# Deeper buffering and a later split in the norm stage's scale, shift and high/low pipeline, with the bias-row scratch moved

A Trainium2 kernel in raw Bass, reviewed for correctness before it was run.

## The reference

~~~python
import math
import jax, jax.numpy as jnp
from jax import lax
import numpy as np
D_MODEL = 1024
BATCH = 1
SEQ = 128
DEPTH = 2
DEC_BATCH = 1
DEC_SEQ = 512
PAST_LEN = 128
GRID_W = 64
HEAD_DIM = 64
GQA_HEADS = 8
GQA_KV_HEADS = 2
GQA_GROUP = GQA_HEADS // GQA_KV_HEADS
GLA_HEADS = 4
GLA_DK = 64
GLA_DV = 128
GLA_RANK = 16
GLA_TAU = 16.0
GLA_CHUNK = 64
DIFF_HEADS = 4
DIFF_DV = 2 * HEAD_DIM
N_BRANCH = 3
BRANCH_W = 512
FFN_HIDDEN = ((8 * D_MODEL + 3 * 256 - 1) // (3 * 256)) * 256
ROPE_THETA = 10000.0
Q_BLOCK = 128
EPS = 1e-6
SPLIT_SIZES = (
    GQA_HEADS * HEAD_DIM, GQA_KV_HEADS * HEAD_DIM, GQA_KV_HEADS * HEAD_DIM,
    GLA_HEADS * GLA_DK, GLA_HEADS * GLA_DK, GLA_HEADS * GLA_DV, 2 * GLA_RANK, GLA_HEADS * GLA_DV,
    DIFF_HEADS * 2 * HEAD_DIM, DIFF_HEADS * 2 * HEAD_DIM, DIFF_HEADS * DIFF_DV,
    N_BRANCH * D_MODEL,
)
N_IN = sum(SPLIT_SIZES)
kernel_name = 'hybrid_diffusion_gqa_gla_diffattn_step'
def rms_norm(x, g):
    x32 = x.astype(jnp.float32)
    y = x32 * lax.rsqrt(jnp.mean(x32 * x32, axis=-1, keepdims=True) + EPS)
    return (y * g.astype(jnp.float32)).astype(x.dtype)
def split_columns(z):
    points, acc = [], 0
    for s in SPLIT_SIZES[:-1]:
        acc += s
        points.append(acc)
    return jnp.split(z, points, axis=-1)
def axial_rope_angles(n_tokens):
    n_rows = n_tokens // GRID_W
    row = jnp.repeat(jnp.arange(n_rows, dtype=jnp.float32), GRID_W)
    col = jnp.tile(jnp.arange(GRID_W, dtype=jnp.float32), n_rows)
    n_freq = HEAD_DIM // 4
    freqs = ROPE_THETA ** (-jnp.arange(n_freq, dtype=jnp.float32) / n_freq)
    return row[:, None] * freqs, col[:, None] * freqs
def rope_half(x, ang):
    ang = ang.reshape((1, ang.shape[0]) + (1,) * (x.ndim - 3) + (ang.shape[-1],))
    cos, sin = jnp.cos(ang), jnp.sin(ang)
    x1, x2 = jnp.split(x, 2, axis=-1)
    return jnp.concatenate([x1 * cos - x2 * sin, x2 * cos + x1 * sin], axis=-1)
def apply_axial_rope(x, angles):
    ang_row, ang_col = angles
    x32 = x.astype(jnp.float32)
    half = HEAD_DIM // 2
    out = jnp.concatenate([rope_half(x32[..., :half], ang_row), rope_half(x32[..., half:], ang_col)], axis=-1)
    return out.astype(x.dtype)
def sweep_query_blocks(fn, q):
    b, n = q.shape[:2]
    nb = n // Q_BLOCK
    blocks = jnp.moveaxis(q.reshape((b, nb, Q_BLOCK) + q.shape[2:]), 1, 0)
    out = lax.map(fn, blocks)
    return jnp.moveaxis(out, 0, 1).reshape((b, n) + out.shape[3:])
def gqa_block(q, k, v):
    s = jnp.einsum('bqkgd,bskd->bkgqs', q, k).astype(jnp.float32) * (HEAD_DIM ** -0.5)
    p = jax.nn.softmax(s, axis=-1).astype(v.dtype)
    return jnp.einsum('bkgqs,bskd->bqkgd', p, v)
def diff_block(q, k, v, lam):
    s = jnp.einsum('bqhmd,bshmd->bhmqs', q, k).astype(jnp.float32) * (HEAD_DIM ** -0.5)
    p = jax.nn.softmax(s, axis=-1)
    p = p[:, :, 0] - lam * p[:, :, 1]
    return jnp.einsum('bhqs,bshe->bqhe', p.astype(v.dtype), v)
def gla_chunked(q, k, v, log_a, s0):
    b, n, h, dk = q.shape
    dv = v.shape[-1]
    nc = n // GLA_CHUNK
    f32 = jnp.float32
    q = q.astype(f32).reshape(b, nc, GLA_CHUNK, h, dk)
    k = k.astype(f32).reshape(b, nc, GLA_CHUNK, h, dk)
    v = v.astype(f32).reshape(b, nc, GLA_CHUNK, h, dv)
    cum = jnp.cumsum(log_a.astype(f32).reshape(b, nc, GLA_CHUNK, h, dk), axis=2)
    last = cum[:, :, -1]
    q_dec = q * jnp.exp(cum)
    k_inv = k * jnp.exp(-cum)
    k_to_end = k * jnp.exp(last[:, :, None] - cum)
    mask = jnp.tril(jnp.ones((GLA_CHUNK, GLA_CHUNK), dtype=bool))
    a = jnp.where(mask, jnp.einsum('bcihd,bcjhd->bchij', q_dec, k_inv), 0.0)
    o_intra = jnp.einsum('bchij,bcjhe->bcihe', a, v)
    ds = jnp.einsum('bcjhd,bcjhe->bchde', k_to_end, v)
    def step(s, inp):
        decay, d = inp
        return decay[..., None] * s + d, s
    s_final, s_prev = lax.scan(step, s0.astype(f32), (jnp.moveaxis(jnp.exp(last), 1, 0), jnp.moveaxis(ds, 1, 0)))
    s_prev = jnp.moveaxis(s_prev, 0, 1)
    o_inter = jnp.einsum('bcihd,bchde->bcihe', q_dec, s_prev)
    return (o_intra + o_inter).reshape(b, n, h, dv), s_final
def gla_bidirectional(q, k, v, log_a, s0):
    o_f, s_f = gla_chunked(q, k, v, log_a[:, :, 0], s0[:, 0])
    flip = lambda t: jnp.flip(t, axis=1)
    o_b, s_b = gla_chunked(flip(q), flip(k), flip(v), flip(log_a[:, :, 1]), s0[:, 1])
    return o_f + flip(o_b), jnp.stack([s_f, s_b], axis=1)
def token_mixers(h, p, l, angles, ctx):
    b, n = h.shape[:2]
    (gq, gk, gv, lq, lk, lv, lr, lgo, dq, dk, dv, merge) = split_columns(h @ p['w_in'][l])
    gq = rms_norm(gq.reshape(b, n, GQA_HEADS, HEAD_DIM), p['gqa_q_norm'][l])
    gk = rms_norm(gk.reshape(b, n, GQA_KV_HEADS, HEAD_DIM), p['gqa_k_norm'][l])
    gv = gv.reshape(b, n, GQA_KV_HEADS, HEAD_DIM)
    dq = rms_norm(dq.reshape(b, n, DIFF_HEADS, 2, HEAD_DIM), p['diff_q_norm'][l])
    dk = rms_norm(dk.reshape(b, n, DIFF_HEADS, 2, HEAD_DIM), p['diff_k_norm'][l])
    dv = dv.reshape(b, n, DIFF_HEADS, DIFF_DV)
    if angles is not None:
        gq, gk = apply_axial_rope(gq, angles), apply_axial_rope(gk, angles)
        dq, dk = apply_axial_rope(dq, angles), apply_axial_rope(dk, angles)
    if ctx is None:
        gk_all, gv_all, dk_all, dv_all = gk, gv, dk, dv
        s0 = jnp.zeros((b, 2, GLA_HEADS, GLA_DK, GLA_DV), jnp.float32)
    else:
        c_gk, c_gv, c_state, c_dk, c_dv = ctx
        gk_all = jnp.concatenate([gk, c_gk.astype(gk.dtype)], axis=1)
        gv_all = jnp.concatenate([gv, c_gv.astype(gv.dtype)], axis=1)
        dk_all = jnp.concatenate([dk, c_dk.astype(dk.dtype)], axis=1)
        dv_all = jnp.concatenate([dv, c_dv.astype(dv.dtype)], axis=1)
        s0 = c_state
    gqa_out = sweep_query_blocks(lambda qb: gqa_block(qb, gk_all, gv_all),
                                 gq.reshape(b, n, GQA_KV_HEADS, GQA_GROUP, HEAD_DIM)).reshape(b, n, BRANCH_W)
    lq = lq.reshape(b, n, GLA_HEADS, GLA_DK) * (GLA_DK ** -0.5)
    lk = lk.reshape(b, n, GLA_HEADS, GLA_DK)
    lv = lv.reshape(b, n, GLA_HEADS, GLA_DV)
    z = jnp.einsum('bnzr,zrf->bnzf', lr.reshape(b, n, 2, GLA_RANK), p['gla_alpha_up'][l]) + p['gla_alpha_bias'][l]
    log_a = (jax.nn.log_sigmoid(z.astype(jnp.float32)) / GLA_TAU).reshape(b, n, 2, GLA_HEADS, GLA_DK)
    o_gla, s_new = gla_bidirectional(lq, lk, lv, log_a, s0)
    gla_out = rms_norm(o_gla.astype(h.dtype), p['gla_out_norm'][l]) * jax.nn.silu(lgo.reshape(b, n, GLA_HEADS, GLA_DV))
    gla_out = gla_out.reshape(b, n, BRANCH_W)
    lam_init = 0.8 - 0.6 * math.exp(-0.3 * l)
    lp = p['diff_lambda'][l].astype(jnp.float32)
    lam = jnp.exp(jnp.sum(lp[0] * lp[1])) - jnp.exp(jnp.sum(lp[2] * lp[3])) + lam_init
    d_out = sweep_query_blocks(lambda qb: diff_block(qb, dk_all, dv_all, lam), dq)
    diff_out = (rms_norm(d_out, p['diff_sub_norm'][l]) * (1.0 - lam_init)).reshape(b, n, BRANCH_W)
    outs = jnp.stack([gqa_out, gla_out, diff_out], axis=2)
    y = jnp.einsum('bnie,ied->bnid', outs, p['w_branch'][l])
    gates = jax.nn.sigmoid(merge.reshape(b, n, N_BRANCH, D_MODEL))
    mixed = jnp.sum(gates * y, axis=2) @ p['w_out'][l]
    return mixed, (gk, gv, s_new.astype(h.dtype), dk, dv)
def layer(x, cond, p, l, angles, ctx):
    mod = jax.nn.silu(cond) @ p['w_mod'][l] + p['b_mod'][l]
    sh1, sc1, g1, sh2, sc2, g2 = jnp.split(mod, 6, axis=-1)
    h = rms_norm(x, p['norm1'][l]) * (1.0 + sc1) + sh1
    mixed, ctx_out = token_mixers(h, p, l, angles, ctx)
    x = x + g1 * mixed
    h = rms_norm(x, p['norm2'][l]) * (1.0 + sc2) + sh2
    a, u = jnp.split(h @ p['w_ffn_in'][l], 2, axis=-1)
    x = x + g2 * ((jax.nn.silu(a) * u) @ p['w_ffn_out'][l])
    return x, ctx_out
def setup_inputs(seed: int = 0) -> dict:
    key = jax.random.key(seed)
    ks = jax.random.split(key, 32)
    nrm = lambda k, shape, s=1.0: jax.random.normal(k, shape, jnp.float32) * s
    gain = lambda k, shape: 1.0 + 0.02 * jax.random.normal(k, shape, jnp.float32)
    return {
        'x_prompt': nrm(ks[0], (BATCH, SEQ, D_MODEL)),
        'x_sample': nrm(ks[1], (DEC_BATCH, DEC_SEQ, D_MODEL)),
        'c': nrm(ks[2], (DEC_BATCH, D_MODEL)),
        'cache_gqa_k': nrm(ks[3], (DEC_BATCH, DEPTH, PAST_LEN, GQA_KV_HEADS, HEAD_DIM)),
        'cache_gqa_v': nrm(ks[4], (DEC_BATCH, DEPTH, PAST_LEN, GQA_KV_HEADS, HEAD_DIM)),
        'state_gla': nrm(ks[5], (DEC_BATCH, DEPTH, 2, GLA_HEADS, GLA_DK, GLA_DV)),
        'cache_diff_k': nrm(ks[6], (DEC_BATCH, DEPTH, PAST_LEN, DIFF_HEADS, 2, HEAD_DIM)),
        'cache_diff_v': nrm(ks[7], (DEC_BATCH, DEPTH, PAST_LEN, DIFF_HEADS, DIFF_DV)),
        'c_ctx': nrm(ks[8], (D_MODEL,)),
        'w_mod': nrm(ks[9], (DEPTH, D_MODEL, 6 * D_MODEL), 0.5 * D_MODEL ** -0.5),
        'b_mod': nrm(ks[10], (DEPTH, 6 * D_MODEL), 0.01),
        'norm1': gain(ks[11], (DEPTH, D_MODEL)),
        'norm2': gain(ks[12], (DEPTH, D_MODEL)),
        'w_in': nrm(ks[13], (DEPTH, D_MODEL, N_IN), D_MODEL ** -0.5),
        'gqa_q_norm': gain(ks[14], (DEPTH, HEAD_DIM)),
        'gqa_k_norm': gain(ks[15], (DEPTH, HEAD_DIM)),
        'gla_alpha_up': nrm(ks[16], (DEPTH, 2, GLA_RANK, GLA_HEADS * GLA_DK), GLA_RANK ** -0.5),
        'gla_alpha_bias': nrm(ks[17], (DEPTH, 2, GLA_HEADS * GLA_DK), 0.1),
        'gla_out_norm': gain(ks[18], (DEPTH, GLA_DV)),
        'diff_q_norm': gain(ks[19], (DEPTH, HEAD_DIM)),
        'diff_k_norm': gain(ks[20], (DEPTH, HEAD_DIM)),
        'diff_lambda': nrm(ks[21], (DEPTH, 4, HEAD_DIM), 0.1),
        'diff_sub_norm': gain(ks[22], (DEPTH, DIFF_DV)),
        'w_branch': nrm(ks[23], (DEPTH, N_BRANCH, BRANCH_W, D_MODEL), BRANCH_W ** -0.5),
        'w_out': nrm(ks[24], (DEPTH, D_MODEL, D_MODEL), D_MODEL ** -0.5),
        'w_ffn_in': nrm(ks[25], (DEPTH, D_MODEL, 2 * FFN_HIDDEN), D_MODEL ** -0.5),
        'w_ffn_out': nrm(ks[26], (DEPTH, FFN_HIDDEN, D_MODEL), FFN_HIDDEN ** -0.5),
    }
def reference(x_prompt, x_sample, c, cache_gqa_k, cache_gqa_v, state_gla, cache_diff_k, cache_diff_v,
              c_ctx, w_mod, b_mod, norm1, norm2, w_in, gqa_q_norm, gqa_k_norm, gla_alpha_up, gla_alpha_bias,
              gla_out_norm, diff_q_norm, diff_k_norm, diff_lambda, diff_sub_norm, w_branch, w_out,
              w_ffn_in, w_ffn_out):
    p = {
        'w_mod': w_mod, 'b_mod': b_mod, 'norm1': norm1, 'norm2': norm2, 'w_in': w_in,
        'gqa_q_norm': gqa_q_norm, 'gqa_k_norm': gqa_k_norm, 'gla_alpha_up': gla_alpha_up,
        'gla_alpha_bias': gla_alpha_bias, 'gla_out_norm': gla_out_norm, 'diff_q_norm': diff_q_norm,
        'diff_k_norm': diff_k_norm, 'diff_lambda': diff_lambda, 'diff_sub_norm': diff_sub_norm,
        'w_branch': w_branch, 'w_out': w_out, 'w_ffn_in': w_ffn_in, 'w_ffn_out': w_ffn_out,
    }
    y_prompt = x_prompt
    cond_ctx = c_ctx[None, None, :]
    ctx_tensors = []
    for l in range(DEPTH):
        y_prompt, ctx_t = layer(y_prompt, cond_ctx, p, l, None, None)
        ctx_tensors.append(ctx_t)
    new_gqa_k = jnp.stack([t[0] for t in ctx_tensors], axis=1)
    new_gqa_v = jnp.stack([t[1] for t in ctx_tensors], axis=1)
    new_state_gla = jnp.stack([t[2] for t in ctx_tensors], axis=1)
    new_diff_k = jnp.stack([t[3] for t in ctx_tensors], axis=1)
    new_diff_v = jnp.stack([t[4] for t in ctx_tensors], axis=1)
    angles = axial_rope_angles(x_sample.shape[1])
    y_sample = x_sample
    cond_lat = c[:, None, :]
    for l in range(DEPTH):
        ctx = (cache_gqa_k[:, l], cache_gqa_v[:, l], state_gla[:, l], cache_diff_k[:, l], cache_diff_v[:, l])
        y_sample, _ = layer(y_sample, cond_lat, p, l, angles, ctx)
    return (y_prompt, y_sample, new_gqa_k, new_gqa_v, new_state_gla, new_diff_k, new_diff_v)
_drawn_inputs = setup_inputs
def setup_inputs(seed=0):
    import zlib
    import numpy as np
    out = dict(_drawn_inputs(seed))
    spreads = {}
    factors = {'cache_gqa_k': 8.0,
     'cache_gqa_v': 7.8,
     'state_gla': 8.0,
     'norm2': 6.828,
     'gqa_q_norm': 8.0,
     'gqa_k_norm': 7.666,
     'gla_out_norm': 22.955,
     'diff_q_norm': 8.0,
     'diff_k_norm': 2.916,
     'diff_lambda': 3.588,
     'diff_sub_norm': 30.863,
     'cache_diff_k': 8.0,
     'cache_diff_v': 8.0}
    for name, (base, spread) in spreads.items():
        noise = np.random.default_rng([zlib.crc32(name.encode()), seed]).standard_normal(out[name].shape)
        drawn = base * np.exp(spread * noise) if base else spread * noise
        out[name] = __import__('jax').numpy.asarray(drawn.astype(out[name].dtype))
    for name, factor in factors.items():
        out[name] = (out[name] * factor).astype(out[name].dtype)
    return out
~~~

## The kernel before

This version passed the check below.

Parts that the change does not touch are left out, as marked.

~~~python
import math
from contextlib import ExitStack, contextmanager
import numpy as np
import concourse.bass as bass
from concourse import mybir
F32 = mybir.dt.float32
F32R = mybir.dt.float32r
I32 = mybir.dt.int32
ACT = mybir.ActivationFunctionType
ALU = mybir.AluOpType
AX = mybir.AxisListType
ds = bass.ds
P = 128
D = 1024
KT = D // P
DEPTH = 2
SEQ, DEC, PAST = 128, 512, 128
TT = (SEQ + DEC) // P
CTX = TT - 1
HALF = 320
TILE_AT = [0, 128, 384, 512, 256]
T = 2 * HALF
HD = 64
BW = 512
RANK = 16
TAU = 16.0
CH = 64
NCH = T // CH
FF = 2816
FT = FF // P
EPS = 1e-6
SLAB = 2048
W256 = 256
C_GQ, C_GK, C_GV, C_LQ, C_LK, C_LV, C_LR, C_LGO, C_DQ, C_DK, C_DV, C_MG = (
    0, 512, 640, 768, 1024, 1280, 1792, 1824, 2336, 2848, 3360, 3872)
K_ID, K_ONE, K_LAM = 0, 128, 258
K_COLS = 264
G_MF, G_MB, G_CM, G_COLS = 0, 128, 256, 256 + T
RING = 10
ROW_BANK = [0, 1, 2, 3, 4, 5, 6, 7, 0, 1]
ROW_BACK = [2, 2, 10, 10, 10, 10, 10, 10, 8, 8]
class Signal:
    def __init__(self, sem):
        self.sem, self.base, self.local = sem, 0, 0
    def step(self, ins, by=1):
        ins.then_inc(self.sem, by)
        self.local += by
        return self.sem, self.base + self.local
# ... lines 49 to 57 left out
    for k, (s, n) in per_round.items():
        s.base, s.local = began[k] + (stop - start) * n, 0
def tok(buf, tt):
    return buf[:, TILE_AT[tt]:TILE_AT[tt] + P]
def chunk_pos(idx):
    return TILE_AT[idx // 2] // CH + idx % 2
def segments(buf):
    step = buf.ap[-1][0]
    assert step == 1
    lat = bass.AP(buf.tensor, buf.offset, [list(buf.ap[0]), [384, 2], [1, 256]])
    return lat, buf[:, 256:384].rearrange("p (h c) -> p h c", h=2)
def psum_segments(ps, pair):
    base = ps[:, 2 * pair, :]
    return [bass.AP(base.tensor, base.offset + at, [list(base.ap[0]), [step, 2], [1, n]])
            for at, step, n in ((0, 576, 256), (256, 256, CH))]
class Stages:
    def __init__(self, nc, ctx):
        self.nc, self.ctx, self.sems = nc, ctx, {}
        at = self.at
        self.xT = at("xT", [P, KT, T], 0)
        self.hH = at("hH", [P, KT, T], 20480, F32R)
        self.hL = at("hL", [P, KT, T], 40960, F32R)
        self.raw = at("raw", [P, 2, SLAB], 61440)
        self.wH = at("wH", [P, 2, SLAB], 77824, F32R)
        self.wL = at("wL", [P, 2, SLAB], 94208, F32R)
        x0, x1 = 110592, 110592 + 61440
        small = [x1 + 30720]
        def place(name, shape):
            t = at(name, shape, small[0])
            small[0] += -(-4 * int(np.prod(shape[1:])) // 32) * 32
            return t
        self.cst = place("cst", [P, K_COLS])
        self.sc = place("sc", [P, KT, 2])
        self.mod = place("mod", [P, 48, 2])
        self.aff = place("aff", [P, 2, KT, 2])
        self.nw = place("nw", [P, 2, KT])
        self.nlam = place("nlam", [P, 4])
        self.lp = place("lp", [P, 4 * HD])
        self.gains = place("gains", [P, 4, HD])
        self.subn = place("subn", [P, P])
        self.lpw = place("lpw", [P, 2, HD])
        self.mb = place("mb", [P, 48])
        self.sml = place("sml", [P, 160])
        self.modw = [at(f"modw{j}", [P, KT, W256], 61440 + (0, 8192, 32768, 40960)[j]) for j in range(4)]
        self.mrow = at("mrow", [2, 4, 512], 77824 + 8192)
        self.mbr = at("mbr", [48, P], x0 + 20480)
        self.sq = at("sq", [P, 2, T], x0)
        self.std = at("std", [P, T], x0 + 5120)
        self.rstd = at("rstd", [P, T], x0 + 7680)
        self.xn = at("xn", [P, 2, T], x0 + 10240)
        self.hf = at("hf", [P, 2, T], x0 + 15360)
        self.xrow = at("xrow", [P, 2, D], x0)
        self.lv = at("lv", [P, TT, BW], x0)
        self.lg = at("lg", [P, TT, BW], x0 + 10240)
        self.lT = at("lT", [P, 5, T], x0 + 20480)
        g = x0 + 33280
        self.g_min, self.g_abs, self.g_sp, self.g_la, self.g_cum, self.g_eq, self.g_ek = [
            at(name, [P, T], g + 2560 * n)
            for n, name in enumerate(("g_min", "g_abs", "g_sp", "g_la", "g_cum", "g_eq", "g_ek"))]
        g = x1
        self.g_qd = at("g_qd", [P, T], x0 + 33280 + 17920)
        self.g_ki = at("g_ki", [P, T], x0 + 33280 + 20480)
        self.g_ke = at("g_ke", [P, T], x0 + 33280 + 23040)
        self.g_ker = at("g_ker", [P, TT, P], g)
        self.g_s = at("g_s", [P, NCH, P], g + 2560)
        self.g_sf = at("g_sf", [P, P], g + 7680)
        self.g_am = at("g_am", [P, 2, 2, 2, P], g + 8192)
        self.g_au = at("g_au", [32, 2, 256], g + 12288)
        self.g_cst = at("g_cst", [P, G_COLS], g + 14336)
        self.g_on = at("g_on", [P, P], g + 17920)
        self.g_ab = at("g_ab", [P, 2, 2], g + 18432)
        self.g_dec = at("g_dec", [P, NCH], g + 18464)
        self.g_st = at("g_st", [P, 80], g + 18528)
        self.g_sq = place("g_sq", [P, 2, P])
        self.rq = at("rq", [P, 8, TT, P], x1)
        self.glr = at("glr", [P, TT, BW], x1 + 20480)
        self.kv = at("kv", [P, 11, TT + 1, P], x0)
        a = x0 + 33792
        self.r_sq = at("r_sq", [P, 2 * T], a)
        self.r_t = at("r_t", [P, 2 * T], a + 5120)
        self.r_c = at("r_c", [P, 4, TT, HD], a + 10240)
        self.r_s = at("r_s", [P, 4, TT, HD], a + 15360)
        self.r_tab = at("r_tab", [P, 2, TT, HD], a + 20480)
        self.r_st = at("r_st", [P, 4, 20], a + 23040)
        self.e = at("e", [P, 4, T], a)
        self.eT = at("eT", [P, 2, TT, P], a + 10240)
        self.a_st = at("a_st", [P, 32, 8], a + 15360)
        self.o_sq = at("o_sq", [P, 2, 2, P], a + 16384)
        self.a_q = at("a_q", [P, 4, 16], a + 18432)
        self.oH = at("oH", [P, 12, T], x0, F32R)
        self.oL = at("oL", [P, 12, T], x0 + 30720, F32R)
        self.mix = at("mix", [P, KT, T], x1)
        self.gate = at("gate", [P, 2, T], x1 + 20480)
        self.gy = at("gy", [P, 2, T], x1 + 25600)
        self.gH = at("gH", [P, 12, T], x0, F32R)
        self.gL = at("gL", [P, 12, T], x0 + 30720, F32R)
# ... lines 154 to 156 left out
        self.ps = ctx.enter_context(nc.psum_tensor("ps", [P, 8, 512], F32))
    def at(self, name, shape, offset, dt=F32):
        return self.nc.alloc_sbuf_tensor_at(name, shape, dt, offset=16512 + offset)
    def sem(self, name):
        if name not in self.sems:
            self.sems[name] = self.ctx.enter_context(self.nc.semaphore(name))
# ... lines 163 to 174 left out
def high_part(nc, m, act, slot, loaded, used=None):
    act.wait_ge(m.sem(f"slab_loaded{slot}"), loaded)
    if used is not None:
        act.wait_ge(*used)
    nc.scalar.activation(m.wH[:, slot, :], m.raw[:, slot, :], ACT.Copy).then_inc(m.sem("high_ready"), 1)
def low_part(nc, m, dve, s, slot):
    dve.wait_ge(m.sem("high_ready"), s + 1)
    nc.vector.tensor_tensor(m.wL[:, slot, :], m.raw[:, slot, :], m.wH[:, slot, :].bitcast(F32),
                            ALU.subtract).then_inc(m.sem("low_ready"), 1)
def next_load(sp, m, nxt, j, *free):
    if free:
# ... lines 186 to 190 left out
def next_high(nc, m, act, nxt, *used):
    act.wait_ge(m.sem("next_loaded0"), nxt[2])
    if used:
        act.wait_ge(m.sem(used[0]), used[1])
    nc.scalar.activation(m.wH[:, 0, 0:nxt[0]], m.raw[:, 0, 0:nxt[0]], ACT.Copy).then_inc(m.sem("next_high"), 1)
def next_low(engine, m, eng, nxt):
    eng.wait_ge(m.sem("next_high"), 1)
    engine.tensor_tensor(m.wL[:, 0, 0:nxt[0]], m.raw[:, 0, 0:nxt[0]], m.wH[:, 0, 0:nxt[0]].bitcast(F32),
                            ALU.subtract).then_inc(m.sem("next_low"), 1)
def took_loads(sp, m, by=16):
    for slot in range(2):
# ... lines 202 to 239 left out
def first_stage(nc, m, d):
    with m.block() as block:
# ... lines 242 to 270 left out
        def _(dve):
            for tt in range(TT):
                dve.wait_ge(m.sem("row_turned"), tt + 1)
                b = 2 * (tt % 4)
                src = m.ps[:, b:b + 2, :].rearrange("p b (k c) -> p (b k) c", k=4)
                nc.vector.tensor_copy(m.xT[:, :, TILE_AT[tt]:TILE_AT[tt] + P], src).then_inc(m.sem("copied"), 1)
def load_mod(sp, m, d, L, s):
    sp.dma_start(m.modw[s % 4][:, :, :], k_tiles(d["w_mod"], L, s * W256, W256)).then_inc(m.sem(f"mod_loaded{s % 4}"), 16)
# ... lines 279 to 300 left out
def norm(nc, m, d, L, which, nxt):
    shift = (0, 24)[which]
    first = which == 0
    with m.block() as block:
# ... lines 305 to 309 left out
                        sp.wait_ge(m.sem("slab_used"), s - 3)
                    load_mod(sp, m, d, L, s)
            for j in range(2):
                next_load(sp, m, nxt, j, *(("slab_used", 5 + j) if first else ()))
            next_loaded(sp, m, nxt)
        @block.gpsimd
        def _(pool):
            next_low(nc.gpsimd, m, pool, nxt)
        @block.scalar
        def _(act):
            if first:
                small = m.sem("small_params")
                act.dma_start(m.mbr[:, :], d["b_mod"][ds(L, 1), :].rearrange("a (t c) -> (a t) c", c=P)
                              ).then_inc(m.sem("bias_rows"), 16)
                act.dma_start(m.lp[:, :], d["diff_lambda"][ds(L, 1), :, :].rearrange("a b c -> (a b c)").
                              partition_broadcast(P)).then_inc(small, 16)
                act.dma_start(m.nlam[:, 0:2], d["const_lam"][ds(L, 1), :].rearrange("a c -> (a c)").
                              partition_broadcast(P)).then_inc(small, 16)
                for n, name in enumerate(("gqa_q_norm", "diff_q_norm", "gqa_k_norm", "diff_k_norm")):
                    act.dma_start(m.gains[:, n, :], d[name][ds(L, 1), :].rearrange("a c -> (a c)").
                                  partition_broadcast(P)).then_inc(small, 16)
                act.dma_start(m.subn[:, :], d["diff_sub_norm"][ds(L, 1), :].rearrange("a c -> (a c)").
                              partition_broadcast(P)).then_inc(small, 16)
                for n, name in enumerate(("norm1", "norm2")):
                    act.dma_start(m.nw[:, n, :], d[name][ds(L, 1), :].rearrange("a (k p) -> p (a k)", p=P),
                                  allow_slow_non_contiguous=True).then_inc(small, 16)
            for k in range(KT):
                if k >= 2:
                    act.wait_ge(m.sem("summed"), k - 1)
                nc.scalar.activation(m.sq[:, k % 2, :], m.xT[:, k, :], ACT.Square).then_inc(m.sem("squares"), 1)
                if first and k == 1:
                    act.wait_ge(m.sem("lam_sums"), 2)
                    nc.scalar.activation(m.nlam[:, 2:4], m.nlam[:, 2:4], ACT.Exp).then_inc(m.sem("lam_exp"), 1)
                if first and k == 5:
                    act.wait_ge(m.sem("slab_used"), 4)
                    mod_rows(nc, m, 0, 3).then_inc(m.sem("mod_rows"), 1)
            if first:
                act.wait_ge(m.sem("slab_used"), 8)
                mod_rows(nc, m, 2, 5).then_inc(m.sem("mod_rows"), 1)
            act.wait_ge(m.sem("summed"), KT)
            nc.scalar.activation(halves(m.std[:, :]), m.ps[:, 0:2, 0:HALF], ACT.Sqrt,
                                 bias=m.cst[:, K_LAM + 4:K_LAM + 5]).then_inc(m.sem("std"), 1)
            if first:
                act.wait_ge(m.sem("mod_ready"), 1)
            next_high(nc, m, act, nxt)
            for k in range(KT):
                act.wait_ge(m.sem("normed"), k + 1)
                if k >= 2:
                    act.wait_ge(m.sem("low"), k - 1)
                for c, (o, i) in enumerate(zip(segments(m.hf[:, k % 2, :]), segments(m.xn[:, k % 2, :]))):
                    ins = nc.scalar.activation(o, i, ACT.Identity, bias=m.mod[:, shift + k, c:c + 1],
                                               scale=m.aff[:, which, k, c:c + 1])
                ins.then_inc(m.sem("shifted"), 1)
                act.wait_ge(m.sem("shifted"), k + 1)
                nc.scalar.activation(m.hH[:, k, :], m.hf[:, k % 2, :], ACT.Copy).then_inc(m.sem("high"), 1)
        @block.tensor
        def _(pe):
            if first:
                pe.wait_ge(m.sem("bias_rows"), 16)
                nc.tensor.transpose(m.ps[:, 2, 0:48], m.mbr[:, :], m.cst[0:48, K_ID:K_ID + 48]
                                    ).then_inc(m.sem("bias_turned"), 1)
            for k in range(KT):
                if first:
                    mod_slab(nc, pe, m, k, k // 4 + 1, 3 + k // 2).then_inc(m.sem("slab_used"), 1)
                pe.wait_ge(m.sem("squares"), k + 1)
                for n in range(2):
                    last = nc.tensor.matmul(m.ps[:, n, 0:HALF], m.cst[:, K_ONE:K_ONE + P],
                                            m.sq[:, k % 2, n * HALF:(n + 1) * HALF], start=(k == 0), stop=(k == KT - 1))
                last.then_inc(m.sem("summed"), 1)
            if first:
                pe.wait_ge(m.sem("mod_rows"), 2)
                turn_mod(nc, m, 16, 7).then_inc(m.sem("mod_turned"), 1)
        @block.vector
        def _(dve):
            if first:
                order = Signal(m.sem("dve_order"))
                dve.wait_ge(m.sem("small_params"), 9 * 16)
                lp = m.lp[:, :].rearrange("p (a b c) -> p a b c", a=2, b=2)
                done = order.step(nc.vector.tensor_tensor(m.lpw[:, :, :], lp[:, :, 0, :], lp[:, :, 1, :], ALU.mult))
                dve.wait_ge(*done)
                nc.vector.tensor_reduce(m.nlam[:, 2:4], m.lpw[:, :, :], AX.X, ALU.add).then_inc(m.sem("lam_sums"), 2)
                dve.wait_ge(m.sem("lam_exp"), 1)
                done = order.step(nc.vector.tensor_tensor(m.nlam[:, 2:3], m.nlam[:, 3:4], m.nlam[:, 2:3], ALU.subtract))
                dve.wait_ge(*done)
                order.step(nc.vector.tensor_tensor(m.nlam[:, 0:1], m.nlam[:, 2:3], m.nlam[:, 0:1], ALU.add))
                order.step(nc.vector.tensor_scalar(m.subn[:, :], m.subn[:, :], m.nlam[:, 1:2], None, ALU.mult))
                dve.wait_ge(m.sem("bias_turned"), 1)
                done = order.step(nc.vector.tensor_copy(m.mb[:, :], m.ps[:, 2, 0:48]))
                dve.wait_ge(*done)
                dve.wait_ge(m.sem("mod_turned"), 1)
                done = order.step(add_mod_bias(nc, m, 7, 0, 16))
                dve.wait_ge(*done)
                affine(nc, m, dve, order, 0).then_inc(m.sem("mod_ready"), 1)
            dve.wait_ge(m.sem("std"), 1)
            nc.vector.reciprocal(m.rstd[:, :], m.std[:, :]).then_inc(m.sem("rstd"), 1)
            dve.wait_ge(m.sem("rstd"), 1)
            for k in range(KT + 1):
                if k < KT:
                    if k >= 2:
                        dve.wait_ge(m.sem("shifted"), k - 1)
                    nc.vector.tensor_tensor(m.xn[:, k % 2, :], m.xT[:, k, :], m.rstd[:, :], ALU.mult
                                            ).then_inc(m.sem("normed"), 1)
                if k >= 1:
                    dve.wait_ge(m.sem("high"), k)
                    nc.vector.tensor_tensor(m.hL[:, k - 1, :], m.hf[:, (k - 1) % 2, :],
                                            m.hH[:, k - 1, :].bitcast(F32), ALU.subtract).then_inc(m.sem("low"), 1)
def project_gla(nc, m, d, L):
    cols = [C_LV, C_LV + 256, C_LGO, C_LGO + 256, C_LQ, C_LK, C_LR]
    rows, n = 4, len(cols)
    tiles = {4: (0, 1), 5: (0, 1), 6: (0,)}
    done_after = [5, 10, 15, 20, 22, 24, 25]
    with m.block() as block:
        @block.gpsimd
        def _(pool):
            pool.memset(m.g_au[:, :, :], 0.0).then_inc(m.sem("au_zero"), 1)
            pool.memset(m.g_am[:, :, :, :, :], 0.0).then_inc(m.sem("am_zero"), 1)
        @block.sync
        def _(sp):
            took_loads(sp, m)
            for s in range(2, n):
                sp.wait_ge(m.sem("low_ready"), s - 1)
                load_w_in(sp, m, d, L, cols[s], s % 2, m.sem(f"slab_loaded{s % 2}"))
            ld = m.sem("gla_params")
            sp.dma_start(m.g_cst[:, :], d["const_gla"]).then_inc(ld, 16)
            sp.wait_ge(m.sem("au_zero"), 1)
            for z in range(2):
                sp.dma_start(m.g_au[RANK * z:RANK * (z + 1), z, :],
                             d["gla_alpha_up"][ds(L, 1), z, :, :].rearrange("a r c -> (a r) c")).then_inc(ld, 16)
            sp.dma_start(m.g_on[:, :], d["gla_out_norm"][ds(L, 1), :].rearrange("a c -> (a c)").
                         partition_broadcast(P)).then_inc(ld, 16)
            for z in range(2):
                sp.dma_start(m.g_ab[:, z, :], d["gla_alpha_bias"][ds(L, 1), z, :].rearrange("a (h p) -> p (a h)", p=P),
                             allow_slow_non_contiguous=True).then_inc(ld, 16)
            sp.wait_ge(ld, 6 * 16)
        @block.scalar
        def _(act):
            def high(s):
                high_part(nc, m, act, s % 2, 16 * (s // 2 + 1), (m.sem("tile_done"), done_after[s - 2]) if s > 1 else None)
            act.sem_inc(m.sem("high_ready"), 1)
            for s in range(n):
                if s + 1 < n:
                    high(s + 1)
                if s < rows:
                    dst = m.lv if s < 2 else m.lg
                    for tt in range(TT):
                        act.wait_ge(m.sem("tile_done"), 5 * s + tt + 1)
                        nc.scalar.activation(dst[:, tt, (s % 2) * 256:(s % 2 + 1) * 256],
                                             m.ps[:, ROW_BANK[(5 * s + tt) % RING], 0:256], ACT.Copy
                                             ).then_inc(m.sem("tile_copied"), 1)
                else:
                    for col in tiles[s]:
# ... lines 461 to 487 left out
def gla(nc, m, d, L, nxt):
# ... lines 489 to 492 left out
    with m.block() as block:
# ... lines 494 to 514 left out
        def _(act):
            order = Signal(m.sem("act_order"))
            done = order.step(nc.scalar.activation(m.lg[:, :, :], m.lg[:, :, :], ACT.Silu))
            def gates(u):
# ... lines 519 to 525 left out
                act.wait_ge(*done)
                nc.scalar.activation(m.g_sp[:, :], m.g_abs[:, :], ACT.Ln, bias=1.0).then_inc(m.sem("softplus"), 1)
                act.wait_ge(m.sem("cum_done"), u + 1)
                if u:
                    act.wait_ge(m.sem("q_decayed"), u)
                    act.wait_ge(m.sem("k_end"), u)
                    act.wait_ge(m.sem("state_done"), u)
                nc.scalar.activation(m.g_eq[:, :], m.g_cum[:, :], ACT.Exp, scale=1.0 / TAU).then_inc(m.sem("exp_q"), 1)
                nc.scalar.activation(m.g_ek[:, :], m.g_cum[:, :], ACT.Exp, scale=-1.0 / TAU).then_inc(m.sem("exp_k"), 1)
                nc.scalar.activation(m.g_dec[:, :], m.g_cum[:, :].rearrange("p (c t) -> p c t", t=CH)[:, :, last].
                                     rearrange("p c t -> p (c t)"), ACT.Exp, scale=1.0 / TAU).then_inc(m.sem("decay"), 1)
                act.wait_ge(m.sem("to_end"), u + 1)
                nc.scalar.activation(m.g_min[:, :], m.g_la[:, :], ACT.Exp, scale=1.0 / TAU).then_inc(m.sem("exp_end"), 1)
            gates(0)
            for u, (hp, dr) in enumerate(units):
# ... lines 541 to 543 left out
                nc.scalar.activation(m.g_ker[:, 0:4, :].rearrange("p t c -> p (t c)"), m.ps[:, 0, :], ACT.Copy)
                nc.scalar.activation(m.g_ker[:, 4, :], m.ps[:, 1, 0:P], ACT.Copy).then_inc(m.sem("ke_rows"), 1)
                act.wait_ge(m.sem("slab_used"), 4 * u + 4)
                mod_rows(nc, m, 0, 4).then_inc(m.sem("mod_rows"), 1)
# ... lines 548 to 551 left out
                if dr == 1:
# ... lines 553 to 561 left out
                    nc.scalar.activation(m.g_st[:, 20:40][:, half], m.g_st[:, half], ACT.Sqrt, scale=1.0 / P,
                                         bias=m.cst[:, K_LAM + 4:K_LAM + 5]).then_inc(m.sem("o_std"), 1)
        @block.tensor
        def _(pe):
# ... lines 566 to 631 left out
        def _(dve):
# ... lines 633 to 648 left out
            def log_gate(u):
                dve.wait_ge(m.sem("z_min"), u + 1)
                dve.wait_ge(m.sem("softplus"), u + 1)
                nc.vector.tensor_tensor(m.g_la[:, :], m.g_min[:, :], m.g_sp[:, :], ALU.subtract).then_inc(m.sem("la_done"), 1)
            def cumulate(u):
                flip = slice(None, None, -1) if units[u][1] else slice(None)
                dve.wait_ge(m.sem("la_done"), u + 1)
                nc.vector.tensor_tensor_scan(m.g_cum[:, flip], m.g_cst[:, G_CM:G_CM + T], m.g_la[:, flip], 0.0,
                                             ALU.mult, ALU.add).then_inc(m.sem("cum_done"), 1)
            def to_end(u):
                last = slice(CH - 1, CH) if units[u][1] == 0 else slice(0, 1)
# ... lines 660 to 672 left out
            for u, (hp, dr) in enumerate(units):
                if u:
                    dve.wait_ge(m.sem("o_done"), 5 * u)
                dve.wait_ge(m.sem("exp_q"), u + 1)
                nc.vector.tensor_tensor(m.g_qd[:, :], m.lT[:, hp, :], m.g_eq[:, :], ALU.mult).then_inc(m.sem("q_decayed"), 1)
                dve.wait_ge(m.sem("exp_k"), u + 1)
                nc.vector.tensor_tensor(m.g_ki[:, :], m.lT[:, 2 + hp, :], m.g_ek[:, :], ALU.mult).then_inc(m.sem("k_inv"), 1)
                dve.wait_ge(m.sem("exp_end"), u + 1)
                nc.vector.tensor_tensor(m.g_ke[:, :], m.lT[:, 2 + hp, :], m.g_min[:, :], ALU.mult).then_inc(m.sem("k_end"), 1)
                dve.wait_ge(m.sem("decay"), u + 1)
                dve.wait_ge(m.sem("ds_done"), u + 1)
# ... lines 684 to 743 left out
def project_attention(nc, m, d, L):
# ... lines 745 to 761 left out
    with m.block() as block:
        @block.sync
        def _(sp):
            out = m.sem("kv_stored")
            took_loads(sp, m)
            for s in range(2, n):
                sp.wait_ge(m.sem("low_ready"), s - 1)
                load_w_in(sp, m, d, L, slabs[s][0], s % 2, m.sem(f"slab_loaded{s % 2}"))
                if s == 7:
                    sp.wait_ge(m.sem("normed"), 5)
                    sp.dma_start(d["new_gqa_k"][0, ds(L, 1), :, :, :].rearrange("a t h c -> (a t) (h c)"),
                                 m.kv[:, 8, CTX, :]).then_inc(m.sem("k_stored0"), 16)
            for h in range(2):
                sp.wait_ge(m.sem("normed"), 6 + h)
                sp.dma_start(d["new_diff_k"][0, ds(L, 1), :, 2 * h:2 * h + 2, :, :].rearrange("a t h m c -> (a t) h (m c)"),
                             m.kv[:, 2 * h:2 * h + 2, CTX, :]).then_inc(m.sem(f"k_stored{h + 1}"), 16)
# ... lines 778 to 785 left out
        def _(pool):
            pool.wait_ge(m.sem("rope_tables"), 16)
            for kind in range(4):
                w = m.gains[:, kind, :].unsqueeze(1).broadcast_to([P, TT, HD])
                nc.gpsimd.tensor_tensor(m.r_c[:, kind, :, :], m.r_tab[:, 0, :, :], w, ALU.mult).then_inc(m.sem("tables"), 1)
                nc.gpsimd.tensor_tensor(m.r_s[:, kind, :, :], m.r_tab[:, 1, :, :], w, ALU.mult).then_inc(m.sem("tables"), 1)
        @block.scalar
        def _(act):
# ... lines 794 to 803 left out
            for h in range(2):
                act.dma_start(m.kv[:, 10, TT, (1 - h) * HD:(2 - h) * HD], gk[:, h, :]).then_inc(caches, 16)
            def high(s):
                high_part(nc, m, act, s % 2, 16 * (s // 2 + 1), (m.sem("tile_done"), 5 * (s - 1)) if s > 1 else None)
            act.sem_inc(m.sem("high_ready"), 1)
            q = turn = 0
            for s in range(n):
                if s + 1 < n:
                    high(s + 1)
                for tt in range(TT):
                    act.wait_ge(m.sem("tile_done"), 5 * s + tt + 1)
                    nc.scalar.activation(place(s)[:, :, tt, :],
                                         m.ps[:, (5 * s + tt) % 6, 0:256].rearrange("p (b c) -> p b c", b=2),
                                         ACT.Copy).then_inc(m.sem("tile_copied"), 1)
                    for after, buf, b, tiles, stored in turns[s]:
                        if after == tt:
# ... lines 820 to 827 left out
                if s in normed:
# ... lines 829 to 836 left out
                    if q:
                        act.wait_ge(m.sem("normed"), q)
                    nc.scalar.activation(m.r_st[:, 1, 0:10 * nb], m.r_st[:, 0, 0:10 * nb], ACT.Sqrt, scale=1.0 / HD,
                                         bias=m.cst[:, K_LAM + 4:K_LAM + 5]).then_inc(m.sem("head_std"), 1)
                    q += 1
        @block.vector
        def _(dve):
# ... lines 844 to 846 left out
            for s, (_, kind) in enumerate(slabs):
# ... lines 848 to 885 left out
                if s == 4:
                    dve.wait_ge(*done)
                    for h in range(2):
                        ins = nc.vector.tensor_copy(m.kv[:, 10, 0:TT, (1 - h) * HD:(2 - h) * HD],
                                                    m.kv[:, 8, 0:TT, h * HD:(h + 1) * HD])
                ins.then_inc(m.sem("normed"), 1)
                dve.wait_ge(m.sem("normed"), q + 1)
                q += 1
        @block.tensor
        def _(pe):
            turn = 0
            for s in range(n):
                pe.wait_ge(m.sem("low_ready"), s + 1)
                for tt in range(TT):
# ... lines 900 to 903 left out
                    for after, buf, b, tiles, _ in turns[s]:
                        if after == tt:
                            pe.wait_ge(m.sem("normed"), s - 1)
                            if tiles > TT:
                                pe.wait_ge(m.sem("caches"), 6 * 16)
# ... lines 909 to 915 left out
def attention(nc, m, d, L, nxt):
# ... lines 917 to 937 left out
    with m.block() as block:
# ... lines 939 to 1006 left out
        def _(pool):
            done = 0
            for u, i in enumerate(units):
                qt, qb, *_, mp = items[i]
                if mp in (1, "diff"):
                    done += 1
                    pool.wait_ge(m.sem("o_squared"), done)
                    for j in range(1 if mp == 1 else 2):
                        o = m.rq[:, qb + j, qt, :]
                        nc.gpsimd.tensor_tensor(o, o, m.subn[:, :], ALU.mult).then_inc(m.sem("pool_order"), 1)
        @block.scalar
        def _(act):
            def exp(i):
# ... lines 1020 to 1026 left out
                else:
                    for n in range(4):
                        ins = nc.scalar.activation(m.e[:, i % 4, n * P:(n + 1) * P], quad_scores(i)[:, n // 2, n % 2, :],
                                                   ACT.Exp, bias=quad_st(i)[:, n:n + 1], accum_out=quad_st(i)[:, 4 + n:5 + n])
                ins.then_inc(m.sem("exp_done"), 1)
            def copy(u):
                i = units[u]
# ... lines 1034 to 1039 left out
            def square(u):
                qt, qb, *_, mp = items[units[u]]
                if mp in (1, "diff"):
# ... lines 1043 to 1045 left out
                    for j in range(1 if mp == 1 else 2):
                        g = (qb + j - 4) * TT + qt
                        ins = nc.scalar.activation(m.o_sq[:, mixes(u) % 2, j, :], m.rq[:, qb + j, qt, :], ACT.Square,
                                                   accum_out=m.sml[:, g:g + 1])
                    ins.then_inc(m.sem("o_squared"), 1)
            exp(0)
            for i in range(len(items)):
# ... lines 1053 to 1063 left out
        def _(dve):
            order = Signal(m.sem("dve_order"))
            def maximum(i):
# ... lines 1067 to 1069 left out
                else:
                    ins = nc.vector.tensor_reduce(quad_st(i)[:, 0:4].rearrange("p (b j) -> p b j", b=2), quad_scores(i),
                                                  AX.X, ALU.max, negate=True)
                ins.then_inc(m.sem("maximum"), 1)
            def inverse(u):
                i = units[u]
                dve.wait_ge(m.sem("exp_done"), i + 1)
                if items[i][0] == CTX:
                    a = quad_st(i)
                    done = order.step(nc.vector.reciprocal(a[:, 8:12], a[:, 4:8]))
                    if items[i][7] == "diff":
# ... lines 1081 to 1085 left out
                        for j in range(2):
                            first, second = [m.e[:, i % 4, n * P:(n + 1) * P] for n in (j, 2 + j)]
                            ins = nc.vector.scalar_tensor_tensor(out=first, in0=second, scalar=a[:, 12 + j:13 + j],
                                                                 in1=first, op0=ALU.mult, op1=ALU.add)
                        ins.then_inc(m.sem("mixed"), 1)
                    return done
                n = TT * P
                a = m.a_st[:, i % 32, :]
                done = order.step(nc.vector.reciprocal(a[:, 2:3], a[:, 1:2]))
                if items[i][7] == 1:
# ... lines 1096 to 1100 left out
                    nc.vector.scalar_tensor_tensor(out=m.e[:, (i - 1) % 4, 0:n], in0=m.e[:, i % 4, 0:n],
                                                   scalar=a[:, 3:4], in1=m.e[:, (i - 1) % 4, 0:n],
                                                   op0=ALU.mult, op1=ALU.add).then_inc(m.sem("mixed"), 1)
                    done = order.step(nc.vector.reciprocal(a[:, 2:3], b[:, 1:2]))
                return done
            def out(u, done):
# ... lines 1107 to 1110 left out
                if qt == CTX:
# ... lines 1112 to 1116 left out
                    else:
                        dst = m.rq[:, qb:qb + 2, qt, :]
                        src = m.ps[:, 6 + u % 2, 0:2 * P].rearrange("p (j c) -> p j c", j=2)
                        inv = a[:, 8:10].unsqueeze(2).broadcast_to([P, 2, P])
                    nc.vector.tensor_tensor(dst, src, inv, ALU.mult).then_inc(m.sem("o_copied"), 1)
                    return
                if mp is None and half == 0:
                    dve.wait_ge(m.sem("scores"), i + 2)
                w = HD if mp is None else P
                nc.vector.tensor_scalar(m.rq[:, qb, qt, oc:oc + w], m.ps[:, 6 + u % 2, 0:w], m.a_st[:, i % 32, 2:3],
                                        None, ALU.mult).then_inc(m.sem("o_copied"), 1)
            maximum(0)
            maximum(1)
# ... lines 1130 to 1142 left out
def merge(nc, m, d, L, nxt):
# ... lines 1144 to 1146 left out
    with m.block() as block:
# ... lines 1148 to 1162 left out
        def _(act):
            act.sem_inc(m.sem("gates_ready"), 2)
            act.sem_inc(m.sem("high_ready"), 1)
            nc.scalar.activation(m.sml[:, 20:40], m.sml[:, 0:20], ACT.Sqrt, scale=1.0 / P,
                                 bias=m.cst[:, K_LAM + 4:K_LAM + 5]).then_inc(m.sem("o_std"), 1)
            def high(dp, s):
                slot = s % 2
                act.wait_ge(m.sem(f"slab_loaded{slot}"), dp * 48 + 16 * (s // 2 + 1))
                act.wait_ge(m.sem("tile_done"), dp * 12 + 2 * s + 2)
                n = SLAB if slot == 0 else 1024
                nc.scalar.activation(m.wH[:, slot, 0:n], m.raw[:, slot, 0:n], ACT.Copy).then_inc(m.sem("high_ready"), 1)
            for t in range(12):
                act.wait_ge(m.sem("turned"), t + 1)
# ... lines 1176 to 1180 left out
            def split(ks):
                for k in ks:
                    act.wait_ge(m.sem("mixed"), 4 * (k // 2 + 1))
                    nc.scalar.activation(m.hH[:, k, :], m.mix[:, k, :], ACT.Copy).then_inc(m.sem("mix_high"), 1)
            def round_(dp, first, last):
                for i in range(3):
# ... lines 1187 to 1204 left out
        def _(dve):
# ... lines 1206 to 1210 left out
            dve.wait_ge(*done)
            def low(dp, s):
                slot = s % 2
                n = SLAB if slot == 0 else 1024
                dve.wait_ge(m.sem("high_ready"), dp * 6 + s + 1)
                nc.vector.tensor_tensor(m.wL[:, slot, 0:n], m.raw[:, slot, 0:n], m.wH[:, slot, 0:n].bitcast(F32),
                                        ALU.subtract).then_inc(m.sem("low_ready"), 1)
            for t in range(12):
                dve.wait_ge(m.sem("turned_high"), t + 1)
                pair = 2 + t % 2
                nc.vector.tensor_tensor(halves(m.oL[:, t, :]), m.ps[:, 2 * pair:2 * pair + 2, 0:HALF],
                                        halves(m.oH[:, t, :]).bitcast(F32), ALU.subtract).then_inc(m.sem("turned_low"), 1)
                if 1 <= t < 5:
                    o = m.rq[:, 3 + t, :, :]
                    inv = m.sml[:, 40 + TT * (t - 1):40 + TT * t].unsqueeze(2).broadcast_to([P, TT, P])
                    nc.vector.tensor_tensor(o, o, inv, ALU.mult).then_inc(m.sem("o_normed"), 1)
                if t == 8:
                    low(0, 1)
# ... lines 1229 to 1233 left out
            def round_(dp, first, last):
                for i in range(3):
# ... lines 1236 to 1242 left out
                    for c in range(2):
# ... lines 1244 to 1247 left out
                        nc.vector.tensor_tensor(halves(y), halves(m.gate[:, c, :]), m.ps[:, 4 + 2 * c:6 + 2 * c, 0:HALF],
                                                ALU.mult).then_inc(m.sem("gated"), 1)
                        dve.wait_ge(m.sem("gated"), dp * 6 + 2 * i + c + 1 + 2)
                        if i:
# ... lines 1252 to 1259 left out
        def _(pe):
# ... lines 1261 to 1282 left out
            def round_(dp, first):
                for i in range(3):
                    if not (first and i == 0):
                        pe.wait_ge(m.sem("low_ready"), dp * 6 + 2 * i + 3)
                        for c in range(2):
                            pe.wait_ge(m.sem("gates_ready"), dp * 6 + 2 * i + c + 1)
                            transposed_tile(nc, m, 0, c * P, W256, KT, m.hH, m.hL, 0, c).then_inc(m.sem("tile_done"), 1)
                    pe.wait_ge(m.sem("low_ready"), dp * 6 + 2 * i + 4)
                    for c in range(2):
# ... lines 1292 to 1296 left out
def add_gated(nc, m, k, gate_col, pair, signal):
    x = m.xT[:, ds(k, 1), :].rearrange("p a t -> p (a t)")
    src = psum_segments(m.ps, pair)
    for c, seg in enumerate(segments(x)):
        g = m.mod[:, ds(k + gate_col, 1), c:c + 1].rearrange("p a b -> p (a b)")
        ins = nc.vector.scalar_tensor_tensor(out=seg, in0=src[c], scalar=g, in1=seg, op0=ALU.mult, op1=ALU.add)
    ins.then_inc(signal, 1)
def project_out(nc, m, d, L, w, gate_col, k0, nk, cols, aH, aL, nxt=None):
    per = cols // P
# ... lines 1306 to 1514 left out
OUTS = [("y_prompt", (1, SEQ, D)), ("y_sample", (1, DEC, D)), ("new_gqa_k", (1, DEPTH, SEQ, 2, HD)),
        ("new_gqa_v", (1, DEPTH, SEQ, 2, HD)), ("new_state_gla", (1, DEPTH, 2, 4, HD, P)),
        ("new_diff_k", (1, DEPTH, SEQ, 4, 2, HD)), ("new_diff_v", (1, DEPTH, SEQ, 4, P))]
def kernel(**inputs):
# ... lines 1519 to 1522 left out
    for name, a in {**inputs, **constants()}.items():
        a = np.ascontiguousarray(a)
        arrays[f"in_{name}"] = a
        d[name] = nc.dram_tensor(f"in_{name}", a.shape, F32, kind="ExternalInput").ap()
    for name, shape in OUTS:
        d[name] = nc.dram_tensor(f"out_{name}", shape, F32, kind="ExternalOutput").ap()
# ... lines 1529 to 1532 left out
~~~

## The change

The norm stage passes eight 128-feature pieces from the Vector engine (times `rstd`) to the Scalar engine (scale, shift, rounded high part) and back to the Vector engine (low part). The change gives `xn` and `hf` four slots each instead of two. It lets the high copy lag by one piece and the low subtraction by two, so that neither engine waits at once on a result just issued. `mbr` moves behind the larger `hf` to make room.

~~~diff
--- before.py
+++ after.py
@@ -99,14 +99,14 @@
         self.mb = place("mb", [P, 48])
         self.sml = place("sml", [P, 160])
         self.modw = [at(f"modw{j}", [P, KT, W256], 61440 + (0, 8192, 32768, 40960)[j]) for j in range(4)]
         self.mrow = at("mrow", [2, 4, 512], 77824 + 8192)
-        self.mbr = at("mbr", [48, P], x0 + 20480)
+        self.mbr = at("mbr", [48, P], x0 + 30720)
         self.sq = at("sq", [P, 2, T], x0)
         self.std = at("std", [P, T], x0 + 5120)
         self.rstd = at("rstd", [P, T], x0 + 7680)
-        self.xn = at("xn", [P, 2, T], x0 + 10240)
-        self.hf = at("hf", [P, 2, T], x0 + 15360)
+        self.xn = at("xn", [P, 4, T], x0 + 10240)
+        self.hf = at("hf", [P, 4, T], x0 + 20480)
         self.xrow = at("xrow", [P, 2, D], x0)
         self.lv = at("lv", [P, TT, BW], x0)
         self.lg = at("lg", [P, TT, BW], x0 + 10240)
         self.lT = at("lT", [P, 5, T], x0 + 20480)
@@ -351,18 +351,21 @@
                                  bias=m.cst[:, K_LAM + 4:K_LAM + 5]).then_inc(m.sem("std"), 1)
             if first:
                 act.wait_ge(m.sem("mod_ready"), 1)
             next_high(nc, m, act, nxt)
-            for k in range(KT):
-                act.wait_ge(m.sem("normed"), k + 1)
-                if k >= 2:
-                    act.wait_ge(m.sem("low"), k - 1)
-                for c, (o, i) in enumerate(zip(segments(m.hf[:, k % 2, :]), segments(m.xn[:, k % 2, :]))):
-                    ins = nc.scalar.activation(o, i, ACT.Identity, bias=m.mod[:, shift + k, c:c + 1],
-                                               scale=m.aff[:, which, k, c:c + 1])
-                ins.then_inc(m.sem("shifted"), 1)
-                act.wait_ge(m.sem("shifted"), k + 1)
-                nc.scalar.activation(m.hH[:, k, :], m.hf[:, k % 2, :], ACT.Copy).then_inc(m.sem("high"), 1)
+            for k in range(KT + 1):
+                if k < KT:
+                    act.wait_ge(m.sem("normed"), k + 1)
+                    if k >= 4:
+                        act.wait_ge(m.sem("low"), k - 3)
+                    for c, (o, i) in enumerate(zip(segments(m.hf[:, k % 4, :]), segments(m.xn[:, k % 4, :]))):
+                        ins = nc.scalar.activation(o, i, ACT.Identity, bias=m.mod[:, shift + k, c:c + 1],
+                                                   scale=m.aff[:, which, k, c:c + 1])
+                    ins.then_inc(m.sem("shifted"), 1)
+                if k >= 1:
+                    act.wait_ge(m.sem("shifted"), k)
+                    nc.scalar.activation(m.hH[:, k - 1, :], m.hf[:, (k - 1) % 4, :], ACT.Copy
+                                         ).then_inc(m.sem("high"), 1)
         @block.tensor
         def _(pe):
             if first:
                 pe.wait_ge(m.sem("bias_rows"), 16)
@@ -402,18 +405,18 @@
                 affine(nc, m, dve, order, 0).then_inc(m.sem("mod_ready"), 1)
             dve.wait_ge(m.sem("std"), 1)
             nc.vector.reciprocal(m.rstd[:, :], m.std[:, :]).then_inc(m.sem("rstd"), 1)
             dve.wait_ge(m.sem("rstd"), 1)
-            for k in range(KT + 1):
+            for k in range(KT + 2):
                 if k < KT:
-                    if k >= 2:
-                        dve.wait_ge(m.sem("shifted"), k - 1)
-                    nc.vector.tensor_tensor(m.xn[:, k % 2, :], m.xT[:, k, :], m.rstd[:, :], ALU.mult
+                    if k >= 4:
+                        dve.wait_ge(m.sem("shifted"), k - 3)
+                    nc.vector.tensor_tensor(m.xn[:, k % 4, :], m.xT[:, k, :], m.rstd[:, :], ALU.mult
                                             ).then_inc(m.sem("normed"), 1)
-                if k >= 1:
-                    dve.wait_ge(m.sem("high"), k)
-                    nc.vector.tensor_tensor(m.hL[:, k - 1, :], m.hf[:, (k - 1) % 2, :],
-                                            m.hH[:, k - 1, :].bitcast(F32), ALU.subtract).then_inc(m.sem("low"), 1)
+                if k >= 2:
+                    dve.wait_ge(m.sem("high"), k - 1)
+                    nc.vector.tensor_tensor(m.hL[:, k - 2, :], m.hf[:, (k - 2) % 4, :],
+                                            m.hH[:, k - 2, :].bitcast(F32), ALU.subtract).then_inc(m.sem("low"), 1)
 def project_gla(nc, m, d, L):
     cols = [C_LV, C_LV + 256, C_LGO, C_LGO + 256, C_LQ, C_LK, C_LR]
     rows, n = 4, len(cols)
     tiles = {4: (0, 1), 5: (0, 1), 6: (0,)}
~~~

## The check

The check is the build for the chip, then a run in the instruction-level simulator with its race detector on. The run must end, and the outputs must be finite and agree with the reference within bounds. The ways it can end:

A. it passes
B. a data race: two accesses to the same memory (SBUF, PSUM or DRAM) that nothing orders, a PSUM bank conflict among them
C. a semaphore race: a wait that different increments can meet, or an increment or clear that is not ordered with a wait and can change what the wait sees
D. deadlock or hang: instructions wait on each other for ever, whether the build finds the cycle, the simulator stops, or the run times out
E. NaN or inf turns up in an output or on the way
F. wrong values: finite, but they differ from the reference by more than the check allows
G. a read of memory that was never written or still holds another tile's data, or an access out of bounds
H. the build refuses the kernel: no space, an operand or instruction that the hardware rules do not allow, or a check of the builder such as low-precision accumulation
I. the chip stops the program with an error

## The review, before the run

**Address map.** This is the riskiest part, because every tensor is placed by hand. One row of T = 640 floats takes 2560 bytes. Relative to `x0`:
- `sq` covers 0 to 5120, `std` ends at 7680 and `rstd` ends at 10240.
- `xn` with four rows covers 10240 to 20480.
- `hf` with four rows covers 20480 to 30720.
- `mbr` takes 512 bytes per partition, 30720 to 31232.

None of these overlap within the stage, and `x1` lies at 61440. `raw`, `wH`, `wL`, `modw` and `mrow` all end at or below `x0`, so the weight prefetch and the mod slabs are untouched.

**Across stages.**
- `mbr` now lies over the first row of `gL`/`oL`, where it used to lie over `gH`/`oH`. It still lies inside `lT`.
- `hf` now overlaps `lT` where it used to overlap `lg`.
- All of these belong to other `m.block()` stages. The old layout already relied on the stage boundary for exactly such reuse, and so does `project_gla` when it reads `hH`/`hL`.
- `mbr` is read only by the transpose behind `bias_rows` ≥ 16. Later steps use its copy `mb`.

**`xn` slots.** The Vector engine writes `m.xn[:, k % 4, :]`. From k = 4 it first waits for `shifted` ≥ k-3, which means piece k-4 has been shifted and the slot's last reader is done. The Scalar engine reads after `normed` ≥ k+1. Safe.

**`hf` slots.** The Scalar engine writes slot k % 4 after `act.wait_ge(m.sem("low"), k - 3)`.
- That count means the low part of piece k-4 has been taken.
- That subtraction itself waited for `high` ≥ k-3, so the Scalar copy of piece k-4 has also finished. Both readers of the slot are covered.

**High copy.** At trip k it reads slot (k-1) % 4 after `shifted` ≥ k. The increment sits on the second of the two segment activations. The first is earlier on the same engine, as in the passing version. Piece k's shift, possibly still in flight, writes another slot. Trip 8 copies piece 7 from slot 3.

**Low part.** At trip k the Vector engine waits for `high` ≥ k-1, then reads `hf[(k-2)%4]` and `hH[k-2]`. Both are complete for piece k-2. Trips 2 to 9 give eight low parts.

**Counts.** `normed`, `shifted`, `high` and `low` each rise by exactly eight, as before. Each has one incrementing engine in this stage, working in order, so no wait can be met by a foreign increment. Anything that depends on the totals at the block's end sees the same numbers.

**Deadlock, traced.**
- Vector trips 0 to 2 post `normed` = 3 without help, then need `high` = 1.
- Scalar trip 1 needs only `normed` = 2 and posts `high` = 1.
- Vector trip 3 posts `normed` = 4 and needs `high` = 2, which comes from Scalar trip 2 with `normed` = 3.
- Vector trip 4 needs `shifted` = 1, posts `normed` = 5 and needs `high` = 3, from Scalar trip 3.
- Scalar trip 4 needs `normed` = 5 and `low` = 1, both already posted. The same offsets hold up to trip 7.
- At the tail, Vector trip 8 needs `high` = 7 from Scalar trip 7. Vector trip 9 needs `high` = 8 from Scalar trip 8, which needs only `shifted` = 8. Both loops end.

**Other places.** The `first` branch, the PE work, the PSUM banks and `next_high`/`next_low` are unchanged. Slices still have unit step, so the assertion in `segments` holds. Every Vector operand starts at partition 0, so the start-quadrant hazard on the Trainium skill's VectorE page does not arise. Each piece gets the same arithmetic in the same formats. Every slot is fully written before it is read, because the two segments cover columns 0–255, 384–639 and 256–383.

**Least trust.** The relocated `mbr` and the wider `hf` deserve the least, since part of the placement list and some stages are not shown. A hidden tensor live across the norm stage in `x0`+20480 to 31232 would be needed for a fault. The shown stages already treat that range as scratch.

Chances: A 95%, B 2%, C 0.5%, D 0.5%, E 0.3%, F 1%, G 0.3%, H 0.3%, I 0.1%.

Forecast: A.

## The result

The version passed the check.

## Which parts matter

Each of these was run through the same check:

- the change without its part at lines 103 to 103 (from `self.mbr = at("mbr", [48, P], x0 + 20480)`) of the kernel before: passed the check
- the change without its part at lines 355 to 364 (from `for k in range(KT):`) of the kernel before: failed with a data race ("RaceCondition: Single-core race (core 0) / WRITE(xn_76) without proper synchronization with prior op READ(xn_76) which is Activation instruction #33, but this WRITE is only synchronized with Activation instructions through #32. / Prior Instruction I-389 : ACT Activation wait:S[low]>=1 out=[dt.float32@hf_77_set:[[2560, 128], [384, 2], [1, 256]]] in=[dt.float32@xn_76_set:[[2560, 128], [384, 2], [1, 256]], dt.float32@mod_57_set+4:[[96, 128], [1, 1]], dt.float32@aff_58_set+4:[[32, 128], [1, 1]], 0] func=ActivationFunctionType.Identity ")
- the change without its part at lines 406 to 415 (from `for k in range(KT + 1):`) of the kernel before: read memory that it had not written, or went out of bounds ("RuntimeError: Attempt to read data for sbuf tensor xn_76 (id: 33) accessed memory that's uninitialized")

## Why

The change rests on two loops on different engines agreeing about slot numbers and lags. The runs with one loop left old show that neither half stands alone.

**`xn` and the slot modulus.** The Vector engine writes `m.xn[:, k % 4, :]`, and the Scalar engine reads the same slot after `act.wait_ge(m.sem("normed"), k + 1)`.

With the Scalar loop left at `k % 2`, the detector reported a write of `xn` against an earlier Activation read. That read can be placed:
- It carries `wait:S[low]>=1`, which the old loop asks for as `k - 1` at k = 2.
- The offset 4 on `mod` and `aff` fits feature tile 2, column 0, counted in elements.
- Its `xn` operand has no offset, so it is slot 0.

So the old loop at k = 2 reads slot 0. The new Vector loop next writes slot 0 at trip 4, after waiting for `shifted` ≥ 1, and before that for `high` ≥ 2 in trip 3. In the old Scalar order, the copy of piece 1 stands directly before the first activation of piece 2. That fits "only synchronized with Activation instructions through #32" with the read as #33. The write's own trip is not printed; trip 4 is inferred from the slot.

In the full change slot 0 is read for piece 0 and then for piece 4. By trip 4 the Vector engine has waited for `high` ≥ 2, and in the Scalar loop the copy of piece 1 follows the shifts of pieces 0 to 2. The wait `dve.wait_ge(m.sem("shifted"), k - 3)` asks for less, and alone names the right reader, piece k-4.

**The other half.** With the Vector loop left old and the Scalar loop new, `xn` slots 2 and 3 are never written. Counted out, Scalar trip 2 gets `normed` ≥ 3 and reads slot 2, but the old Vector loop put piece 2 in slot 0. The run reported `xn_76` as uninitialized. The message names no slot or trip, but this is the first read that fits.

**`hf` reuse.** Scalar trip k overwrites the slot of piece k-4 after `act.wait_ge(m.sem("low"), k - 3)`. That subtraction waited for `high` ≥ k-3, so both readers of the slot are done. Asking for `low` ≥ k there would hang: in code order the Scalar wait stands before that trip's copy, which posts `high` = k, while Vector trip k+1 needs `high` ≥ k before it posts `low` = k (not run).

**High and low parts.** Vector trip k subtracts piece k-2 after `dve.wait_ge(m.sem("high"), k - 1)`. The lag is 1 on the Scalar side and 2 on the Vector side, and the loop ends `KT + 1` and `KT + 2` drain both. Had the Vector loop stopped at `KT + 1`, `hL` for piece 7 would not be refreshed in that stage (not run).

**`mbr`.** `hf` now covers `x0` + 20480 to 30720, so the old place of `mbr` would share bytes with slot 0. The run with that line left out passed. The code explains it: in the first norm the Vector engine waits for `bias_turned` before it posts any `normed`, and the Scalar engine writes `hf` only after `normed` ≥ 1. The transpose of `mbr` is therefore already finished. The move is tidy, not needed for this check.

**Not settled.** No run separates the deeper buffers from the later split. None shows which of `shifted`, `low` and `high` could be loosened, and nothing here gives a time.

## On a chip

The pass says nothing of whether the longer pipeline is faster; no timing was shown. The high copy also relies on the first segment's activation having landed when the second posts `shifted`, as before the change; the Trainium skill's PSUM page calls the ScalarE queue strict FIFO, but no chip run of this kernel is shown.

## The review in hindsight

The forecast was right. The step that decided it was tracing the lags trip by trip, with `normed`, `shifted`, `high` and `low` each rising eight times and both loops draining at k = 8 and k = 9. The `xn` and `hf` slot checks named the right earlier piece, k-4, in each case.

The ranking of risk finds no support in the runs. It called the address map "the riskiest part" and gave the relocated `mbr` and the wider `hf` the least trust, because part of the placement list and some stages are not shown; the full change passed, and so did the run with `mbr` at its old place. Following `bias_turned` to `normed` to the first write of `hf` would have shown that even a shared address was ordered. The runs that failed were the two with one loop left old, so the agreement of `k % 4` and the lags across the two engines carried the weight. The review checked that correctly but did not single it out.

## What to carry to other kernels

When a ring between two engines is deepened or its lag is changed, check the modulus, the wait offsets and the loop ends on both sides together, and check each slot's last reader against the next writer's wait. One side left at the old depth and lag gave a race in one direction and an unwritten read in the other. An overlap of hand-placed buffers is not a fault by itself: follow the semaphores from the last reader of one to the first writer of the other.
